# A change to a kernel

A Trainium2 kernel in raw Bass. Each change is traced through the code before it is run; then its result is given, and at the end why.

## The inputs

From the reference program:

~~~python
D_MODEL = 1024
BATCH = 1
SEQ = 512
DEPTH = 2
CHUNK = 64
N_MIXERS = 2
N_A = (DEPTH + 1) // 2
N_B = DEPTH // 2
D_RNN = D_MODEL
RG_BLOCKS = 4
RG_BW = D_RNN // RG_BLOCKS
CONV_W = 4
RG_C = 8.0
SB_HEADS = 16
SB_HEAD_DIM = D_MODEL // SB_HEADS
Q_BLOCK = 128
D_FF = int(math.ceil(8 * D_MODEL / 3 / 256) * 256)
RMS_EPS = 1e-6
DEPTH_2 = 1
GRID_W = 64
HEAD_DIM = 64
NA_HEADS = 8
NA_KH_MAX = 8
NA_KW = 16
NA_QBLK = 16
NA_BAND = 2 * NA_KW
NA_W = NA_HEADS * HEAD_DIM
GQA_HEADS = 8
GQA_KV_HEADS = 2
GQA_QBLK = 128
ROPE_THETA = 10000.0
GQA_Q_W = GQA_HEADS * HEAD_DIM
GQA_KV_W = GQA_KV_HEADS * HEAD_DIM
MEM_TOKENS = 256
MEM_HEADS = 4
MEM_HEAD_DIM = 128
MEM_W = MEM_HEADS * MEM_HEAD_DIM
N_BRANCH = 3
BRANCH_WIDTH = 512
GATE_W = N_BRANCH * D_MODEL
IN_W = 3 * NA_W + GQA_Q_W + 2 * GQA_KV_W + MEM_W + GATE_W
N_EXPERTS = 16
EC_CAPACITY_FACTOR = 2
D_FF_EXPERT = 1024
LN_EPS = 1e-5
DN_ALPHA = (2 * DEPTH_2) ** 0.25
DN_BETA = (8 * DEPTH_2) ** -0.25
NEG_INF = -1e30
def setup_inputs(seed=0):
    out = dict(first_inputs(seed))
    for name, value in second_inputs(seed + 1).items():
        if name != "x":
            out[name + "_2"] = value
    return out
def setup_inputs(seed=0):
    import zlib
    import numpy as np
    out = dict(_drawn_inputs(seed))
    spreads = {}
    factors = {'norm_mix_g': 2.92,
     'a_b_r': 8.0,
     'a_b_i': 8.0,
     'b_gate_2': 8.0,
     'na_rpb_2': 29.273,
     'gqa_q_gain_2': 8.0,
     'gqa_k_gain_2': 8.0,
     'ln2_b_2': 2.75}
    for name, (base, spread) in spreads.items():
        noise = np.random.default_rng([zlib.crc32(name.encode()), seed]).standard_normal(out[name].shape)
        drawn = base * np.exp(spread * noise) if base else spread * noise
        out[name] = __import__('jax').numpy.asarray(drawn.astype(out[name].dtype))
    for name, factor in factors.items():
        out[name] = (out[name] * factor).astype(out[name].dtype)
    return out
~~~

## The kernel

This version passes the check below. Parts that the changes do not touch are left out, as marked.

~~~python
import math
from collections import namedtuple
from contextlib import ExitStack
import numpy as np
import concourse.bass as bass
from concourse import mybir
F = mybir.dt.float32
R = mybir.dt.float32r
B16 = mybir.dt.bfloat16
ALU = mybir.AluOpType
ACT = mybir.ActivationFunctionType
AX = mybir.AxisListType
T = 512
D = 1024
DC = 8
FF = 2816
FH = 11
ALPHA = 2.0 ** 0.25
RMS_EPS = 1e-6
LN_EPS = 1e-5
NRAW = 6
NLATE = 4
NSPL = 3
AHEAD = 2
HALVES = 2 * NSPL
W11, T1, T2, W21, T3, W22, T4 = range(7)
NE = 16
CAP = 64
NEARLY = 10
NRING = 16
HALVED = (0, 1, 2)
SPARE = ((4, 23), (0, 39), (1, 39))
NBACK = 4
NGATE = 5
NWARM = 21
VEC = {}
# ... lines 37 to 42 left out
NVEC = _at
CST = {}
# ... lines 45 to 49 left out
NCST = _at
NORMS = (("gmix", 0), ("gffn", 0), ("gmix", 8), ("gffn", 8), ("gfin", 0))
OFF = (0, 512, 1024, 896)
WID = (512, 384, 256, 128)
BAND = (0, 8, 24, 32)
class Signal:
    def __init__(self, sem, known, step=1):
        self.sem, self.known, self.step, self.n, self.at = sem, known, step, 0, {}
    def did(self, *event):
        self.n += self.step
        self.at[event] = self.n
        return self.sem, self.step
    def also(self, *event):
        self.at[event] = self.n
    def __call__(self, *event):
        return self.sem, self.known[event] if self.known is not None else 1
Group = namedtuple("Group", "units total n rhs fresh k0")
Part = namedtuple("Part", "u first tiles ends")
class Order:
    def __init__(self):
        self.steps, self.units, self.groups = [], [], {}
        self.bank, self.before = {}, {}
        self.free, self.freed = list(range(8)), {}
        self.rounded, self.parted, self.first_unit = set(), set(), {}
    def add(self, *step):
        self.steps.append(step)
    def claim(self, *key):
        b = self.free.pop(0)
        self.bank[key], self.before[key] = b, self.freed.get(b)
    def release(self, key, signal, *event):
        b = self.bank[key]
        assert b not in self.free
        self.freed[b] = (signal, event)
        self.free.append(b)
    def only(self, *which):
        self.free = list(which)
    def unit(self, name, idx, tiles):
        self.units.append((name, idx, tiles))
        return len(self.units) - 1
    def group(self, key, units, rhs, fresh=False, n=T, k0=0):
        parts = [u if isinstance(u, Part) else Part(self.unit(*u), 0, u[2], True) for u in units]
        self.groups[key] = Group(parts, sum(p.tiles for p in parts), n, rhs, fresh, k0)
        self.claim(*key)
    def tiles(self, key, k0, k1):
        g, k = self.groups[key], 0
        for p in g.units:
            a, b = max(k, k0), min(k + p.tiles, k1)
            if a < b:
                if a == k and p.first == 0:
                    self.add("ahead", p.u)
                self.add("mm", key, a, b)
            k += p.tiles
    def lin(self, key, units, rhs, fresh=False, n=T, k0=0):
        self.group(key, units, rhs, fresh, n, k0)
        self.tiles(key, 0, self.groups[key].total)
    def lin_steps(self, key, units, rhs, done, fresh=False, n=T, size=4):
        self.group(key, units, rhs, fresh, n)
        total = self.groups[key].total
        for k in range(0, total, size):
            self.tiles(key, k, min(k + size, total))
            if k + size >= total:
                done()
            yield
    def last(self, key):
        return "g", *key
    def size(self, u):
        return 1 if self.units[u][0] == "st" else 2
# ... lines 117 to 130 left out
    def split(self, u):
        if u + 2 < len(self.units) and self.units[u + 2][0] == "st" and self.units[u][0] != "st":
            self.sums(*self.units[u + 2][1])
        name, idx, _ = self.units[u]
        if name != "st":
            if u not in self.parted:
                self.add("split_low" if u in self.rounded else "split", u)
            return
        self.add("split", u)
        if idx[2] == W21:
            self.add("sum", *idx[:2], T4)
            if (idx[1] + 1) % FH:
                self.sums(idx[0], idx[1] + 1, W11)
    def sums(self, layer, i, j):
        if j == W11:
            for t in (T1, T3, T2):
                self.add("sum", layer, i, t)
def step(gen, n=1):
    for _ in range(n):
        if gen is not None:
            next(gen, None)
def finish(gen):
    for _ in gen:
        pass
def rglru_order(o):
    def x(c):
        o.lin(("x", c), [("win", (8 + c,), 8)], "h")
    def x_scaled(c):
        o.add("x_scaled", c)
        o.release(("x", c), "scaled", "x", c)
    def gates(n):
        u = len(o.units)
        o.units.append(("wri", (n,), 8))
        o.add("ahead", u)
        for p in range(2):
            for w in range(2):
                o.claim("ri", n, p, w)
        o.add("gates", n, u)
    def sigmoid(n, p, w):
        o.add("sigmoid", n, p, w)
        o.release(("ri", n, p, w), "gate", "ri", n, p, w)
    def sigmoids(n):
        for p in range(2):
            for w in range(2):
                sigmoid(n, p, w)
    def gt(c):
        o.lin(("gt", c), [("win", (c,), 8)], "h")
    def gelu_in(c):
        o.add("gelu_in", c // 2, c % 2)
        o.release(("gt", c), "scaled", "gt", c)
    def scan(n):
        o.add("gelu", n)
        o.add("scan", n)
    def out(c, last):
        key = ("out", 0, c, "last") if last else ("out", 0, c)
        add_x(o, key, c)
        if last or c > 3:
            normal(o, 1, c)
# ... lines 189 to 263 left out
    def out_part(c):
        o.lin(("out", 0, c), [("wout", (c, slice(None), slice(0, 6)), 6)], "y", fresh=c == 0)
# ... lines 266 to 303 left out
def rest(o, n):
    o.claim("rs", n)
    o.add("rest", n)
    o.release(("rs", n), "root", "rs", n)
def add_x(o, key, c, mul=1.0):
    o.add("add_x", key, c, mul)
    o.release(key, "scaled" if key[0] == "d" else "xup", *key)
def normal(o, n, c):
    o.add("high", n, c)
    if n in (1, 3):
        o.add("differ" if c < 4 else "combine", n, c % 4)
    o.add("low", n, c)
    if n in (1, 3) and c > 3:
        o.add("combine_low", n, c % 4)
def ffn_order(o, layer, norm):
    for half in range(2):
        for f in range(FH):
# ... lines 321 to 325 left out
            def ahead(j):
                o.add("ahead", u + j)
            def product(j, k0=0, k1=4):
                o.add("product", layer, i, j, k0, k1)
            def tap(t):
                o.add("tap", layer, i, t)
            def late(what):
                if f:
                    o.add(what, layer, half, f - 1)
# ... lines 335 to 339 left out
            if i == 0:
# ... lines 341 to 343 left out
                tap("a")
                ahead(T2)
                product(T2, 0, 3)
                ahead(W21)
                product(W21, 3, 4)
                product(T1, 3, 4)
                tap("d")
                product(T2, 3, 4)
                tap("b")
                ahead(W22)
                product(W22)
                ahead(T3)
                product(T3)
                rest(o, norm - 1)
                tap("c")
            else:
                tap("a")
                ahead(T1)
                product(T1)
                late("silu_f")
                tap("d")
                ahead(T2)
                product(T2)
                late("mul_f")
                tap("b")
                ahead(W21)
                product(W21)
                late("high_f")
                ahead(T3)
                product(T3)
                late("low_f")
                tap("c")
                ahead(W22)
                product(W22)
            ahead(T4)
            product(T4)
            o.add("output_b", layer, i)
            o.release(("B", layer, i), "scaled", "b", layer, i)
        o.add("output_a", layer, i)
        o.release(("A", layer, i), "scaled", "a", layer, i)
        for what in ("silu_f", "mul_f", "high_f", "low_f"):
            o.add(what, layer, half, f)
        for c in range(DC):
            key = ("d", layer, half, c)
            o.lin(key, [("wd", (layer, half, c, slice(None), slice(0, 6)), 6),
                        ("wd", (layer, half, c, slice(None), slice(6, 11)), 5)], ("m", layer, half), fresh=c == 0)
            add_x(o, key, c)
            if half == 1:
# ... lines 392 to 396 left out
                def done(c=c, i=i):
                    if c == 0 and i == 0:
                        o.bank[("rs", 2)], o.before[("rs", 2)] = 0, at[0]
                        o.add("rest", 2)
                        at[0] = ("root", ("rs", 2))
                    o.add("qkv", c, i)
                    o.release(("qkv", c, i), "scaled", "qkv", c, i)
# ... lines 404 to 410 left out
            def done(c=c):
                add_x(o, ("out", 1, c), c)
# ... lines 413 to 419 left out
    def natural(c):
        o.claim("vn", c)
        o.add("vn", c)
        o.release(("vn", c), "turned", "vn", c)
    def values(c):
        o.claim("val", c)
        o.add("values", c)
        o.add("heads", c)
        o.release(("val", c), "lo", "o", c)
# ... lines 429 to 453 left out
    def halves():
        while added:
            normal(o, 3, added.pop(0))
# ... lines 457 to 473 left out
def mixer2_order(o):
    o.late = len(o.units)
# ... lines 476 to 486 left out
    def claim_out(*key):
        b = 6 + oring[0] % 2
        oring[0] += 1
        o.bank[key], o.before[key] = b, obank[b]
    def release_out(key, signal, *event):
        obank[o.bank[key]] = (signal, event)
    def natural(key):
        o.claim(*key)
        o.add("natural", key)
        o.release(key, "turned", *key)
    def gate(g, d, size=4):
        def done():
            o.add("gate2", g, d)
            o.release(("gate", g, d), "scaled", "gate", g, d)
        gates.add((g, d))
        yield from o.lin_steps(("gate", g, d), [("w2", (22 + 8 * g + d,), 8)], "h", done, size=size)
    def branch(g, d, size=4):
        def done():
            o.add("branch", g, d)
            o.release(("br", g, d), "gated", "br", g, d)
        if (g, d) not in gates:
            yield from gate(g, d, size)
        yield from o.lin_steps(("br", g, d), [("wbr", (g, d), 4)], ("yp", g), done, fresh=d == 0, size=size)
    def branches(g, size=4):
        for d in range(DC):
            yield from branch(g, d, size)
    def mem_query(h):
        def done():
            if h == 0:
                rest(o, 4)
                o.claim("floor")
                o.add("floor")
                o.release(("floor",), "roped", "floor")
            started[0] = h
            o.add("qm", h)
            o.release(("qm", h), "scaled", "qm", h)
        yield from o.lin_steps(("qm", h), [("w2", (18 + h,), 8)], "h", done, fresh=h == 0)
# ... lines 524 to 547 left out
        def done():
            if name == "k":
                o.add("rope_a", name)
                o.release(("rope", name), "scaled", "rope", name)
            else:
                o.add("query", name)
                o.release(("rope", name), "sq", "rope", name)
                o.add("exchange", name)
# ... lines 556 to 595 left out
        def score(u, k):
            key = ("ms", h, u)
            o.claim(*key)
            o.add("mem_score", h, u, k)
            o.release(key, "prob", *key)
        def turn(u, k):
            key = ("mt", h, u)
            o.claim(*key)
            o.add("mem_turn", h, u, k)
            o.release(key, "turn", *key)
            def values():
                claim_out("mo", h)
                o.add("mem_values", h)
                release_out(("mo", h), "lo", "b", 8 + h)
            return values if u == 3 else None
        return {"n": 4, "there": lambda: started[0] >= h, "score": score, "turn": turn}
    def values_gq():
        def done():
            o.add("vg")
            o.release(("vg",), "scaled", "vg")
        yield from o.lin_steps(("vg",), [("w2", (17,), 8)], "h", done)
        natural(("vgn",))
# ... lines 618 to 637 left out
        def score(u, k):
            for y in range(2):
                o.claim("gs", c, u, y)
            o.add("gqa_score", c, u)
            for y in range(2):
                o.release(("gs", c, u, y), "prob", "gs", c, u, y)
# ... lines 644 to 649 left out
            def values():
                if u == 1:
                    claim_out("go", c)
                o.add("gqa_values", c, u)
                if u == 3:
                    release_out(("go", c), "lo", "b", 4 + c)
# ... lines 656 to 660 left out
                def done(name=name):
                    o.add(name, c)
                    o.release((name, c), "scaled", name, c)
# ... lines 664 to 673 left out
        def score(u, k):
            for y in range(2):
                o.claim("ns", c, u, y)
            o.add("na_score", c, u)
            for y in range(2):
                o.release(("ns", c, u, y), "masked", "ns", c, u, y)
# ... lines 680 to 687 left out
            def values():
                if u == 0:
                    claim_out("no", c)
                o.add("na_values", c, u)
                if u == 3:
                    release_out(("no", c), "lo", "b", c)
# ... lines 694 to 696 left out
    def gqa_work():
        br = branches(2, 2)
        for c in range(1, 4):
            q = rope(f"q{c}", 12 + c, 2)
            for w in "qqqqbbqbbqbb" if c == 1 else "qqqqbbqbbqbbbb":
                step(q if w == "q" else br)
                yield
        yield from br
        yield from na_pairs[0]["qkv"]()
    def na_work():
        br = branches(1, 2)
        for c in range(1, 4):
            q = na_pairs[c]["qkv"]()
            for w in "qqqqqqqqqqqqbbbbqqbbbbbbbb":
                step(q if w == "q" else br)
                yield
        yield from br
        for d in range(2):
            yield from gate(0, d, 2)
# ... lines 716 to 755 left out
    def turned(tb):
        def run():
            for h in range(2):
                o.claim("xt", tb, h)
            o.add("x_turn", tb)
            o.release(("xt", tb, 0), "xnat", tb)
            o.release(("xt", tb, 1), "route", "xt", tb)
        return run
# ... lines 764 to 809 left out
    def gather(q, d):
        o.claim("ga", q, d)
        o.add("gather", q, d)
        o.release(("ga", q, d), "xs", q, d)
    def scatter(i, *tbs):
        for tb in tbs:
            for h in range(2):
                o.claim("sc", i, tb, h)
                o.add("scatter", i, tb, h)
                o.release(("sc", i, tb, h), "xup", "sc", i, tb, h)
    def back(c):
        if c == 0:
            o.add("ident")
        if c:
            o.claim("xb", c - 1)
            o.add("back_turn", c - 1)
            o.release(("xb", c - 1), "xup", "back", c - 1)
        if c < DC:
            o.claim("xr", c)
            o.add("back", c)
            o.release(("xr", c), "back", c)
    def carry(tb, *halves):
        for h in halves:
            o.claim("fin", tb, h)
            o.add("carry", tb, h)
# ... lines 835 to 879 left out
        def y_out(n):
            o.add("y_out", i, n)
            o.release(("y", i, n), "lo", "y2", i, n)
# ... lines 883 to 897 left out
    def scattered(h, *tbs):
        for tb in tbs:
            o.add("scatter", 7, tb, h)
# ... lines 901 to 918 left out
    def normed(tb):
        o.add("norm", 1, tb)
        o.release(("fin", tb, 0), "lnx", "x", 1, tb)
        if tb % 2 == 0:
            o.release(("fin", tb, 1), "lnx", "x", 1, tb, 1)
        for c in (0, 2):
            if tb % 2 == 0:
                o.claim("ot", tb // 2, c)
            o.add("out_turn", tb, c)
    def right(tb):
        o.add("norm_right", tb)
        o.release(("fin", tb, 1), "ln", "x", 1, tb)
        for c in (4, 6):
            o.claim("ot", tb // 2, c)
            o.add("out_turn", tb - 1, c)
            o.add("out_turn", tb, c)
# ... lines 935 to 944 left out
def whole_order():
    o = Order()
    rglru_order(o)
    ffn_order(o, 0, 2)
    sb_order(o)
    ffn_order(o, 1, 4)
    us = mixer2_order(o)
    o.n_dense = len(o.units)
    experts_order(o, us)
    o.settle()
    return o
def program(nc, I, OUT, plan, stop=None):
    o = whole_order()
    S = {}
    with ExitStack() as ctx:
        def sb(name, shape, dt=F, cx=None):
            return (cx or ctx).enter_context(nc.sbuf_tensor(name, shape, dt))
        def signal(name, step=1):
            S[name] = Signal(ctx.enter_context(nc.semaphore("s_" + name)), plan[name] if plan is not None else None, step)
            return S[name]
        PS = ctx.enter_context(nc.psum_tensor("PS", [128, 8, 512], F))
        X = sb("X", [128, DC, T])
        V = sb("V", [128, NVEC])
        C = sb("C", [128, NCST])
        LC = sb("LC", [128, 16])
        WRT = sb("WRT", [128, DC, NE])
        AF = sb("AF", [128, 4 * NE])
        PO = sb("PO", [128, 4 * NE])
        SM = sb("SM", [128, 16])
        PICK = sb("PICK", [128, 16])
        LV = sb("LV", [128, 1])
        dense = ExitStack()
        RS = sb("RS", [128, T], F, dense)
        ST = sb("ST", [128, T], F, dense)
        SQ = sb("SQ", [128, 2, T], F, dense)
        SA = sb("SA", [128, T], F, dense)
        HH = sb("HH", [128, DC, T], R, dense)
        HL = sb("HL", [128, DC, T], R, dense)
        RAW = [sb(f"RAW{i}", [128, 1024], F, dense) for i in range(NLATE)]
# ... lines 984 to 986 left out
        XT = sb("XT", [128, 2, 4, 256], F, dense)
        WH = [sb(f"WH{i}", [128, 1024], R, dense) for i in range(NSPL)]
        WL = [sb(f"WL{i}", [128, 1024], R, dense) for i in range(NSPL)]
        GX = sb("GX", [128, 2, T], F, dense)
# ... lines 991 to 994 left out
        YH = sb("YH", [128, DC, T], R, ph)
        YL = sb("YL", [128, DC, T], R, ph)
        XB = [sb(f"XB{i}", [128, T + 4], F, ph) for i in range(2)]
        XC = [sb(f"XC{i}", [128, T], F, ph) for i in range(4)]
        XCH = [sb(f"XCH{i}", [128, T], R, ph) for i in range(4)]
        XCL = [sb(f"XCL{i}", [128, T], R, ph) for i in range(4)]
        GG = [sb(f"GG{i}", [128, T], F, ph) for i in range(2)]
        RI = [sb(f"RI{i}", [128, 2, T], F, ph) for i in range(2)]
        pa = ExitStack()
        ON = sb("ON", [128, 128], F, pa)
        WM = sb("WM", [128, T], R, pa)
        pa.close()
        TA = [sb(f"TA{i}", [128, 3, T], F, ph) for i in range(2)]
        ph.close()
        MH, ML, G1, S1, U1 = [None] * 2, [None] * 2, [None] * 2, [None] * 2, [None] * 2
        SH, SO, NG = [None] * 2, [None] * 2, [None] * 2
# ... lines 1011 to 1022 left out
        OH = sb("OH", [128, DC, T], R, ph)
        OL = sb("OL", [128, DC, T], R, ph)
        QK = [sb(f"QK{i}", [128, 3, T], F, ph) for i in range(2)]
        VN = [sb(f"VN{i}", [128, T], F, ph) for i in range(2)]
        ZP = [sb(f"ZP{i}", [128, 1280], F, ph) for i in range(2)]
        WT = [sb(f"WT{i}", [128, 1280], F, ph) for i in range(2)]
        IB = sb("IB", [128, 256], B16, ph)
        ph.close()
        ph = ExitStack()
        YP = [sb(f"YP{i}", [128, 2, 4, T], R, ph) for i in range(2)]
        ACC = sb("ACC", [128, DC, T], F, ph)
        HB = sb("HB", [128, 24], F, ph)
        pa = ExitStack()
        pk = ExitStack()
        AT = sb("AT", [128, 4, T], F, pk)
        pk.close()
        VZ = sb("VZ", [128, 2, T], F, pa)
        KS = sb("KS", [128, 2, T], R, pa)
        pm = ExitStack()
        MKV = sb("MKV", [128, 4, 2, 256], F, pm)
        QM = sb("QM", [128, 2, T], F, pm)
        PM = [sb(f"PM{i}", [128, 256], F, pm) for i in range(3)]
        PT = [sb(f"PT{i}", [128, 2, T], F, pm) for i in range(2)]
# ... lines 1046 to 1048 left out
        PG = [sb(f"PG{i}", [128, T], F, pg) for i in range(4)]
        pg.close()
        pn = ExitStack()
        BM = [None] * 4
        NV, BI = [None] * 2, [None] * 2
# ... lines 1054 to 1058 left out
        NB = sb("NB", [128, 4, 256], F, pn)
# ... lines 1060 to 1064 left out
        GH = sb("GH", [128, DC, T], R, ph)
        GL = sb("GL", [128, DC, T], R, ph)
# ... lines 1067 to 1070 left out
        XF = sb("XF", [128, 4, D], F, pa)
        pa.close()
        XL = sb("XL", [128, 4, D], R, px)
        early = [sb(f"SL{i}", [128, 2048], F, px) for i in range(3)]
        XH = sb("XH", [128, 4, D], R, px)
        pa = ExitStack()
        WK = sb("WK", [64, 256], F, pa)
        UT = sb("UT", [128, 256], R, pa)
        CH = sb("CH", [128, 8 * NE], R, pa)
        PQ = sb("PQ", [128, 8 * NE], F, pa)
        LT = sb("LT", [128, T], F, pa)
        AP2 = sb("AP2", [128, 2, 2, 32], F, pa)
        T8 = sb("T8", [64, CAP + 1], F, pa)
        TB = sb("TB", [NE, CAP + 1], F, pa)
        TH = sb("TH", [NE, 1], F, pa)
        pa.close()
        XS = sb("XS", [128, DC, 256], F, px)
        PE = sb("PE", [128, 4, 256], R, px)
        HG = [sb("HG", [128, 512], F, px)[:, :], C[:, CST["ones"] + 2048:CST["ones"] + 2560]]
        HT = [t.rearrange("p (c n) -> p c n", n=128) for t in HG]
        late = [sb(f"SL{i}", [128, 2048], F, px) for i in (15, 10, 11)]
# ... lines 1092 to 1098 left out
        YOH = sb("YOH", [128, D], R, px)
        YOL = sb("YOL", [128, D], R, px)
        GT = [sb(f"GT{i}", [128, T], R, px) for i in range(2)]
        SL = early + late + once + x_slots
        assert CST["ones"] + 2560 == NCST and len(early) == NEARLY and len(SL) == NRING + len(SPARE)
        BN = sb("BN", [128, 4, 2, 6], F, px)
        MV = sb("MV", [128, 4, 2], F, px)
        SD = sb("SD", [128, 3, 4], F, px)
        GA = sb("GA", [128, 8], F, px)
        IR = sb("IR", [128, 128], R, px)
        px.close()
        d_vec, d_cst, d_out, d_end = (signal(n, 16) for n in ("d_vec", "d_cst", "d_out", "d_end"))
        d_x = [signal(f"d_x{i}", 16) for i in range(DC)]
        d_raw = [signal(f"d_raw{i}", 16) for i in range(NRAW)]
        d_mem = signal("d_mem", 16)
        d_pair = signal("d_pair", 16)
        d_bias = [signal(f"d_bias{i}", 16) for i in range(2)]
        d_slot = [signal(f"d_slot{i}", 16) for i in range(NRING + len(SPARE))]
        lin, red, att, tr, ex = (signal(n) for n in ("lin", "red", "att", "tr", "ex"))
        whs, hi, sq, root, gate, soft, prob, turn, silu, yout, xnat, lnx = (signal(n) for n in (
            "whs", "hi", "sq", "root", "gate", "soft", "prob", "turn", "silu", "yout", "xnat", "lnx"))
        wlo, summed, lo, rsv, scaled, conv, xup, turned, stick, smax, masked, gated, roped, route, xs, mul, ln = (
            signal(n) for n in ("wlo", "summed", "lo", "rsv", "scaled", "conv", "xup", "turned", "stick", "smax",
                                "masked", "gated", "roped", "route", "xs", "mul", "ln"))
        sa, pool, acc, xnl, back = (signal(n) for n in ("sa", "pool", "acc", "xnl", "back"))
        wsum, differ, comb, kept = (signal(n) for n in ("wsum", "differ", "comb", "kept"))
        def vec(n, i=0):
            return V[:, VEC[n] + i:VEC[n] + i + 1]
        def cst(n, a=0, w=128):
            return C[:, CST[n] + a:CST[n] + a + w]
        ident, ones, bones, anti = cst("ident"), cst("ones"), cst("bones"), cst("anti")
        MF = AT[:, :, :].rearrange("p a (b n) -> p (a b) n", n=256)
        MMH = YP[1][:, 0, :, :].rearrange("p a (b n) -> p (a b) n", n=256)
        MML = YP[1][:, 1, :, :].rearrange("p a (b n) -> p (a b) n", n=256)
        NQ = [AT[:, 2 - 2 * i:4 - 2 * i, :] for i in range(2)]
        VG, Z = VZ[:, 0, :], VZ[:, 1, :]
        VC = GX[:, 0, :]
        FLOOR = PO[:, 0:8]
        RQ = {f"q{c}": AF[:, 8 * (c % 2):8 * (c % 2) + 8] for c in range(4)}
        ROPE = {"k": (KS[:, 0, :], KS[:, 1, :])}
        for c in range(4):
            ROPE[f"q{c}"] = YP[1][:, 0, c, :], YP[1][:, 1, c, :]
        BEFORE = {"q0": "k", "q1": "q0", "q2": "q1", "q3": "q2"}
        NT = [t[:, :].rearrange("p (j n) -> p j n", n=128) for t in (ST, SA)]
        units, nu = o.units, len(o.units)
        fetch, fetch_of = [], {}
        for u, (name, idx, nt) in enumerate(units):
            if u == o.late:
                late_fetch = len(fetch)
            if name != "st":
                fetch_of[u] = len(fetch)
                fetch.append((u, name, idx, nt, u))
            elif idx[2] == W11:
                l, i, _ = idx
                for m, name, last in (("g", "wg", T4), ("u", "wu", W22), ("e", None, T4)):
                    fetch_of[m, l, i] = len(fetch)
                    fetch.append(((m, l, i), name, (l, i), 8, u + last))
        raw_of = {f[0]: n % NRAW if n < late_fetch else (n - late_fetch) % NLATE for n, f in enumerate(fetch)}
        before_in, last_by = [], {}
        for f in fetch:
            before_in.append(last_by.get(raw_of[f[0]]))
            last_by[raw_of[f[0]]] = f[4]
        held, holder = [], {}
        for u in range(nu):
# ... lines 1163 to 1165 left out
        def rows(tb, h):
            return X[:, 4 * h:4 * h + 4, 128 * tb:128 * tb + 128]
        def bank(*key):
            return PS[:, o.bank[key], :]
        def by_row(t):
            return t.rearrange("p (r c i) -> p r c i", r=8, c=4)
        def by_column(t):
            return t.rearrange("p (c n) -> p c n", c=4)[:, :, ::-1].rearrange("p c (r i) -> p r c i", i=16)
        def window(cb, t):
            return t.rearrange("p (r w) -> p r w", r=8)[:, :, BAND[cb]:BAND[cb] + 32]
        def heads_bank(h):
            return PS[:, 3 * h:3 * h + 3, :].rearrange("p a b -> p (a b)")
        def freed(*key):
            name, event = o.before[key]
            return S[name](*event)
# ... lines 1181 to 1204 left out
        def slot(i):
            return where[i]
        def split_slot(W, u):
            h = o.pos[u] % HALVES
            return W[h // 2][:, 512 * (h % 2):512 * (h % 2) + 512 * o.size(u)]
        def weights(l, i, which):
            m, x = {W11: ("g", 0), W21: ("g", 1), T4: ("g", 1), T1: ("u", 0), W22: ("u", 1), T3: ("e", 0), T2: ("e", 1)}[which]
            return RAW[raw_of[m, l, i]][:, 512 * x:512 * x + 512]
        def unscaled(u):
            name, idx, nt = units[u]
            return weights(*idx) if name == "st" else RAW[raw_of[u]][:, 0:nt * 128]
        def sp_program(e):
            e.dma_start(V[:, :], I["vec"]).then_inc(*d_vec.did())
            for n, (u, name, idx, nt, _) in enumerate(fetch):
# ... lines 1219 to 1222 left out
                if name is None:
                    _, l, i = u
                    for t, m in ((T3, "wu"), (T2, "wg")):
                        e.dma_start(weights(l, i, t).rearrange("p (a b) -> p a b", a=4), I[m][l, i][:, 0:4]).then_inc(
                            *d_raw[raw_of[u]].did(*u, *(() if t == T2 else (t,))))
                    continue
# ... lines 1229 to 1235 left out
                dst = (dst.rearrange("p (c a b) -> p c a b", c=4, a=2) if by_k or name == "wout" and isinstance(idx[0], slice)
                       else dst.rearrange("p (a b) -> p a b", a=nt))
                e.dma_start(dst, src).then_inc(*d_raw[raw_of[u]].did(*(u if isinstance(u, tuple) else (u,))))
            for n, i in enumerate(issue):
                j, src = slot(i), loads[i]
                if n == 0:
                    e.wait_ge(*lin(*o.last(("br", 0, DC - 1))))
                elif n == 7:
                    e.wait_ge(*lo("g", DC - 1))
# ... lines 1245 to 1267 left out
                if i < len(loads) - 4:
                    e.dma_start(SL[j][:, :], src).then_inc(*d_slot[j].did(i))
                else:
                    dst = SL[j][:, :].rearrange("p (e f n) -> p e f n", e=2, f=2)
                    e.dma_start(dst[:, 0], src[0]).then_inc(*d_slot[j].did(i, "first"))
                    e.dma_start(dst[:, 1], src[1]).then_inc(*d_slot[j].did(i))
            for half, c in ((0, 2), (0, 0), (0, 6), (0, 4), (1, 2), (1, 6)):
                t = slice(256 * half, 256 * half + 256)
# ... lines 1276 to 1278 left out
            e.wait_ge(*d_end(1, 4))
        def pool_program(e):
            e.memset(WM[:, :].bitcast(F), 1.0).then_inc(*pool.did("warm"))
            e.memset(ON[:, :], 1.0).then_inc(*pool.did("ones"))
            for i in range(2):
                e.memset(XB[i][:, 0:4], 0.0).then_inc(*pool.did("pad", i))
            for kind, *a in o.steps:
                if kind == "high" and a[0]:
                    pool_norm(e, *a)
                elif kind == "differ":
                    n, m = a
                    x_ready(e, n, m)
                    e.tensor_tensor(S1[n // 2][:, m // 2, 256 * (m % 2):256 * (m % 2) + 256], X[:, m, 0:256], X[:, m, 256:512],
                                    ALU.subtract).then_inc(*differ.did(n, m))
                elif kind == "sigmoid" and a[2] == 1:
                    n, p, _ = a
                    e.wait_ge(*gate("ri", n, p, 1))
                    e.tensor_tensor(RI[p][:, 1, :], RI[p][:, 1, :], XC[2 * (n % 2) + p][:, :], ALU.mult).then_inc(
                        *pool.did("ix", n, p))
# ... lines 1298 to 1307 left out
                elif kind == "na_bias":
# ... lines 1309 to 1315 left out
                    for p in range(2):
                        for r in range(8):
                            src = bass.AP(I["rpb"].tensor, (2 * c + p) * 465 + 31 * r, [[1, 16], [31, 8], [1, 48]])
                            dst = BI[c % 2][16 * r:16 * r + 16, p, :].rearrange("i (a w) -> i a w", a=8)
                            e.dma_start(dst, src).then_inc(*d_bias[c % 2].did(c, p, r))
                elif kind == "na_mask":
                    c, cb = a
# ... lines 1323 to 1336 left out
                    tb, = a
                    e.wait_ge(*tr("xt", tb, 1))
                    e.wait_ge(*hi("xh", tb))
                    e.tensor_tensor(XL[:, tb, :], XF[:, tb, :], XH[:, tb, :].bitcast(F), ALU.subtract).then_inc(
                        *xnl.did(tb))
                elif kind == "branch" and a[0] == 1:
                    _, d = a
                    e.wait_ge(*gated("br", 1, d))
                    e.tensor_tensor(ACC[:, d, :], ACC[:, d, :], GX[:, d % 2, :], ALU.add).then_inc(*acc.did(1, d))
        def dve_sum(e, l, i, which):
            u, dst = o.first_unit[l, i], weights(l, i, which)
            other = weights(l, i, {T1: W11, T3: W22, T2: T3, T4: T2}[which])
            if which in (T1, T3):
                for m in ("g", "u") if which == T1 else ("u", "e"):
                    e.wait_ge(*d_raw[raw_of[m, l, i]](m, l, i))
            elif which == T2:
                e.wait_ge(*wsum(l, i, T3))
            else:
                e.wait_ge(*wsum(l, i, T2))
                e.wait_ge(*wlo("u", u + W21))
            e.tensor_tensor(dst, dst, other, ALU.add).then_inc(*wsum.did(l, i, which))
        def pool_norm(e, n, c):
            e.wait_ge(*sq(n, c))
            if c == 0:
                e.tensor_copy(SA[:, :], SQ[:, 0, :]).then_inc(*sa.did(n, 0))
            else:
                e.wait_ge(*sa(n, c - 1))
                e.tensor_tensor(SA[:, :], SA[:, :], SQ[:, c % 2, :], ALU.add).then_inc(*sa.did(n, c))
        def x_ready(e, n, c):
            if n == 0:
                e.wait_ge(*d_x[c]())
            else:
                e.wait_ge(*xup(*((None, ("out", 0, c) if c > 3 else ("out", 0, c, "last"), ("d", 0, 1, c), ("out", 1, c) if c % 2 else ("out", 1, c, "last"),
                                  ("d", 1, 1, c))[n])))
        def act_split(e, u):
            name, idx, nt = units[u]
            n = nt * 128
            if name != "st":
                e.wait_ge(*d_raw[raw_of[u]](u))
            elif idx[2] in (W11, W21, W22):
                m = ("u" if idx[2] == W22 else "g", *idx[:2])
                e.wait_ge(*d_raw[raw_of[m]](*m))
            else:
                e.wait_ge(*wsum(*idx))
            for v in held[u]:
                e.wait_ge(*lin("u", v))
            e.activation(split_slot(WH, u)[:, 0:n], unscaled(u), ACT.Copy).then_inc(*whs.did("u", u))
        def act_softmax(e, key, P, Sc, k, scale, free):
            if free is not None:
                e.wait_ge(*free)
            e.wait_ge(*smax("m", *key))
            e.activation(P, Sc, ACT.Exp, bias=SM[:, 4 * k + 1:4 * k + 2], scale=scale,
                         accum_out=SM[:, 4 * k + 2:4 * k + 3]).then_inc(*prob.did(*key))
        def act_turn(e, key, dst, n):
            e.wait_ge(*tr(*key))
            e.activation(dst, bank(*key)[:, 0:128 * n].rearrange("p (j q) -> p j q", j=n), ACT.Copy).then_inc(
                *turn.did(*key))
        def act_program(e):
            for c in range(DC):
                e.dma_start(X[:, c, :], I["x"][:, c, :]).then_inc(*d_x[c].did())
            for kind, *a in o.steps:
# ... lines 1398 to 1424 left out
                elif kind == "tap":
                    l, i, t = a
                    z = i % 2
                    if i == 0:
                        e.wait_ge(*lo("s", 1 + 2 * l, 3))
                    e.wait_ge(*lin("u", o.first_unit[l, i] + {"a": W11, "d": T1, "b": T2, "c": T3}[t]))
                    dst = {"a": G1[l][:, z, 0:256], "d": S1[l][:, z, 0:256], "b": U1[l][:, z, 0:256],
                           "c": U1[l][:, z, 256:512]}[t]
                    e.activation(dst, bank("B" if t == "d" else "A", l, i)[:, 0:256], ACT.Copy).then_inc(*kept.did(t, l, i))
                elif kind == "squares":
                    e.dma_start(C[:, :], I["cst"]).then_inc(*d_cst.did("c"))
# ... lines 1436 to 1534 left out
                elif kind == "gate2":
                    g, d = a
                    G = ACC[:, d, :] if g == 2 else GX[:, d % 2, :]
# ... lines 1538 to 1561 left out
                elif kind == "query":
                    name, = a
                    e.wait_ge(*lin(*o.last(("rope", name))))
                    e.wait_ge(*lo("rope", BEFORE[name]))
                    e.activation(Z, bank("rope", name), ACT.Copy, scale=vec("qg")).then_inc(*root.did("raw", name))
# ... lines 1567 to 1572 left out
                elif kind == "query_norm":
                    name, = a
                    e.wait_ge(*roped("sum", name))
                    e.activation(RQ[name], RQ[name], ACT.Sqrt).then_inc(*root.did("rope", name))
                elif kind == "rope_d":
# ... lines 1578 to 1706 left out
                elif kind == "halves":
                    tb, = a
                    for h in range(2):
                        e.wait_ge(*xup("sc", 6, tb, h))
                        e.activation(XH[:, tb, 512 * h:512 * h + 512].rearrange("p (c t) -> p c t", c=4), rows(tb, h),
                                     ACT.Copy).then_inc(*hi.did("sum", tb, h))
                elif kind == "out" and a[1] % 4 == 0:
                    half, c = a
# ... lines 1715 to 1724 left out
        def dve_split(e, u):
            n = units[u][2] * 128
            wh, wl = (split_slot(W, u)[:, 0:n] for W in (WH, WL))
            e.wait_ge(*whs("u", u))
            e.tensor_tensor(wl, unscaled(u), wh.bitcast(F), ALU.subtract).then_inc(*wlo.did("u", u))
        def dve_low(e, dst, src, high, *event):
            e.wait_ge(*hi(*event))
            e.tensor_tensor(dst, src, high.bitcast(F), ALU.subtract).then_inc(*lo.did(*event))
        def dve_scaled(e, dst, src, done, event, m=1.0, r=None):
            r = RS[:, 0:T] if r is None else r
            e.wait_ge(*lin(*done))
            if m == 1.0:
                e.tensor_tensor(dst, src, r, ALU.mult).then_inc(*scaled.did(*event))
            else:
                e.scalar_tensor_tensor(out=dst, in0=src, scalar=m, in1=r, op0=ALU.mult, op1=ALU.mult).then_inc(
                    *scaled.did(*event))
        def dve_softmax_max(e, key, Sc, k, scale):
            m, nm = SM[:, 4 * k:4 * k + 1], SM[:, 4 * k + 1:4 * k + 2]
            if Sc is not None:
                e.wait_ge(*att(*key))
                e.tensor_reduce(m, Sc, AX.X, ALU.max).then_inc(*masked.did(*key))
            e.wait_ge(*masked(*key))
            e.tensor_scalar(nm, m, -scale, None, ALU.mult).then_inc(*smax.did("m", *key))
        def dve_softmax_div(e, key, P, k):
            su, ri = SM[:, 4 * k + 2:4 * k + 3], SM[:, 4 * k + 3:4 * k + 4]
            e.wait_ge(*prob(*key))
            e.reciprocal(ri, su).then_inc(*smax.did("r", *key))
            e.wait_ge(*smax("r", *key))
            e.tensor_scalar(P, P, ri, None, ALU.mult).then_inc(*smax.did("p", *key))
        def dve_program(e):
            for kind, *a in o.steps:
# ... lines 1756 to 1876 left out
                elif kind == "add_x":
                    key, c, m = a
                    if key == ("out", 0, c, "last"):
                        e.wait_ge(*xup("out", 0, c))
                    e.wait_ge(*lin(*o.last(key)))
                    if key[0] == "d":
                        _, l, half, _ = key
# ... lines 1884 to 1893 left out
                elif kind == "mul_f":
                    l, half, f = a
                    i = half * FH + f
                    U = U1[l][:, i % 2, :]
# ... lines 1898 to 1904 left out
                elif kind == "output_b":
                    l, i = a
                    G, U, P = (t[l][:, i % 2, :] for t in (G1, U1, S1))
                    e.wait_ge(*kept("c", l, i))
                    e.tensor_tensor(U[:, 256:512], P[:, 0:256], U[:, 256:512], ALU.subtract).then_inc(*comb.did("r22", l, i))
                    e.wait_ge(*lin("u", o.first_unit[l, i] + W22))
                    e.tensor_tensor(G[:, 0:256], bank("B", l, i)[:, 256:512], G[:, 0:256], ALU.add).then_inc(
                        *comb.did("r11", l, i))
# ... lines 1913 to 1916 left out
                elif kind == "output_a":
                    l, i = a
                    e.wait_ge(*lin("u", o.first_unit[l, i] + T4))
                    e.tensor_tensor(G1[l][:, i % 2, 256:512], bank("A", l, i)[:, 0:256], RS[:, 256:512], ALU.mult).then_inc(
                        *scaled.did("a", l, i))
# ... lines 1922 to 1987 left out
                elif kind == "mk":
                    h, = a
                    e.wait_ge(*lin(*o.last(("mk", h))))
                    e.tensor_copy(MKV[:, h, 0, :], bank("mk", h)[:, 0:256]).then_inc(*scaled.did("mk", h))
                elif kind == "mv_out":
# ... lines 1993 to 2004 left out
                elif kind == "gate2":
                    g, d = a
                    G = ACC[:, d, :] if g == 2 else GX[:, d % 2, :]
# ... lines 2008 to 2012 left out
                elif kind == "branch":
                    g, d = a
                    G = ACC[:, d, :] if g == 2 else GX[:, d % 2, :]
                    e.wait_ge(*gate("g", g, d))
                    e.wait_ge(*lin(*o.last(("br", g, d))))
                    e.scalar_tensor_tensor(out=G, in0=G, scalar=1.0, in1=bank("br", g, d), op0=ALU.add,
                                           op1=ALU.mult).then_inc(*gated.did("br", g, d))
# ... lines 2020 to 2053 left out
                elif kind == "query_norm":
# ... lines 2055 to 2057 left out
                    e.wait_ge(*red("rope", name))
                    e.tensor_tensor(RQ[name], bank("rope_n", name)[:, 0:8], FLOOR, ALU.add).then_inc(*roped.did("sum", name))
                    e.wait_ge(*root("rope", name))
                    e.reciprocal(RQ[name], RQ[name]).then_inc(*roped.did("rq", name))
# ... lines 2062 to 2072 left out
                elif kind == "gqa_score":
# ... lines 2074 to 2089 left out
                    for y in range(2):
                        P = PG[2 * (u % 2) + y][:, :]
# ... lines 2092 to 2105 left out
                elif kind == "nv":
                    c, = a
                    if c:
                        e.wait_ge(*tr("nvn", c - 1, 1))
                    e.wait_ge(*lin(*o.last(("nv", c))))
                    for cb in range(4):
                        e.tensor_tensor(NB[:, cb, :].rearrange("p (r w) -> p r w", r=8), window(cb, bank("nv", c)),
# ... lines 2113 to 2183 left out
                elif kind == "affinity":
# ... lines 2185 to 2191 left out
                    e.wait_ge(*prob("route"))
                    e.tensor_reduce(m4, lg, AX.X, ALU.add).then_inc(*route.did("sum"))
                    e.wait_ge(*route("sum"))
                    e.reciprocal(m4, m4).then_inc(*route.did("div"))
                    e.wait_ge(*route("div"))
# ... lines 2197 to 2325 left out
        def pe_product(e, l, i, j, k0, k1):
# ... lines 2327 to 2338 left out
            for k in range(k0, k1):
                if i == 0:
                    e.wait_ge(*(lo("h", n, k) if j == W11 else lo("h", n, 4 + k) if j in (W21, T4) else lo("s", n, k)))
                if j in (T1, T2, T3):
                    s = {T1: 0, T2: 1, T3: 2}[j]
# ... lines 2344 to 2382 left out
        def pe_turn(e, key, parts):
            for j, src in enumerate(parts):
                m = e.transpose(bank(*key)[:, 128 * j:128 * j + 128], src, ident)
                if j == len(parts) - 1:
                    m.then_inc(*tr.did(*key))
        def pe_program(e):
            for kind, *a in o.steps:
# ... lines 2390 to 2840 left out
                elif kind == "carry":
                    tb, h = a
                    out, cols = bank("fin", tb, h), slice(512 * h, 512 * h + 512)
                    e.wait_ge(*freed("fin", tb, h))
                    e.wait_ge(*lo("sum", tb, h))
                    e.matmul(out, IR[:, :], XH[:, tb, cols], start=True, stop=False, skip_group_check=True)
                    e.matmul(out, IR[:, :], XL[:, tb, cols], start=False, stop=False, skip_group_check=True)
# ... lines 2848 to 2865 left out
def _consts():
    c = np.zeros((128, NCST), np.float32)
    i = np.arange(128)
    def put(n, a):
        c[:, CST[n]:CST[n] + a.shape[1]] = a
# ... lines 2871 to 2894 left out
    put("iota", np.tile(np.arange(1, 65, dtype=np.float32), (128, 1)))
    return c
def _tiles(w):
    k, n = w.shape
    return np.ascontiguousarray(w.reshape(k // 128, 128, n // 128, 128).transpose(2, 1, 0, 3))
# ... lines 2900 to 2903 left out
    def put(n, v):
        vec[:, VEC[n]:VEC[n] + v.shape[1]] = v
# ... lines 2906 to 2943 left out
        "wg": np.stack([_tiles(w) for w in f["ffn_w_gate"]]),
        "wu": np.stack([_tiles(w) for w in f["ffn_w_up"]]),
# ... lines 2946 to 2957 left out
def _build(nc, arrays, plan, stop=None):
    aps = {n: nc.dram_tensor(f"in_{n}_dram", a.shape, mybir.dt.from_np(a.dtype), kind="ExternalInput").ap()
           for n, a in arrays.items()}
    out = nc.dram_tensor("out_dram", (DC, 128, T), F, kind="ExternalOutput").ap()
    return program(nc, aps, out, plan, stop)
def kernel(**inputs):
    import concourse.bacc as _bacc
    from concourse.bass_utils import run_bass_kernel_spmd as _run
    arrays = _layout(inputs)
    plan = _build(_bacc.Bacc("TRN2", target_bir_lowering=False, num_devices=1), arrays, None)
    nc = _bacc.Bacc("TRN2", target_bir_lowering=False, num_devices=1)
    _build(nc, arrays, plan)
    r = _run(nc, [{f"in_{n}_dram": a for n, a in arrays.items()}], core_ids=[0])
    got = r.results[0]["out_dram"]
    return np.ascontiguousarray(got.reshape(D, T).T)[None]
~~~

## The check

Each version is built for the chip and then run in the instruction-level simulator with its race detector on. The run must end, and the outputs must be finite and agree with the reference within bounds. A version can fail by a data race, a semaphore race, a deadlock, NaN or inf, wrong values, a read of memory that it has not written, or a refusal by the build. The simulator fills memory that was never written with NaN and refuses most reads of bytes that still belong to an earlier tile.

## Change 1, to the kernel above

~~~diff
--- before.py
+++ after.py
@@ -137,14 +137,16 @@
                 self.add("split_low" if u in self.rounded else "split", u)
             return
         self.add("split", u)
-        if idx[2] == W21:
+        if idx[2] == W11:
+            self.add("sum", *idx[:2], T2)
+        elif idx[2] == W22:
             self.add("sum", *idx[:2], T4)
-            if (idx[1] + 1) % FH:
-                self.sums(idx[0], idx[1] + 1, W11)
+        elif idx[2] == W21 and (idx[1] + 1) % FH:
+            self.sums(idx[0], idx[1] + 1, W11)
     def sums(self, layer, i, j):
         if j == W11:
-            for t in (T1, T3, T2):
-                self.add("sum", layer, i, t)
+            self.add("sum_in", layer, i, T1)
+            self.add("sum_in", layer, i, T3)
 def step(gen, n=1):
     for _ in range(n):
         if gen is not None:
@@ -360,21 +362,21 @@
                 tap("a")
                 ahead(T1)
                 product(T1)
-                late("silu_f")
                 tap("d")
                 ahead(T2)
                 product(T2)
-                late("mul_f")
+                late("silu_f")
                 tap("b")
                 ahead(W21)
                 product(W21)
-                late("high_f")
+                late("mul_f")
                 ahead(T3)
                 product(T3)
-                late("low_f")
+                late("high_f")
                 tap("c")
                 ahead(W22)
                 product(W22)
+                late("low_f")
             ahead(T4)
             product(T4)
             o.add("output_b", layer, i)
@@ -1121,6 +1123,7 @@
             signal(n) for n in ("wlo", "summed", "lo", "rsv", "scaled", "conv", "xup", "turned", "stick", "smax",
                                 "masked", "gated", "roped", "route", "xs", "mul", "ln"))
         sa, pool, acc, xnl, back = (signal(n) for n in ("sa", "pool", "acc", "xnl", "back"))
+        d_sum = {t: signal(f"d_sum{t}", 16) for t in (T1, T3)}
         wsum, differ, comb, kept = (signal(n) for n in ("wsum", "differ", "comb", "kept"))
         def vec(n, i=0):
             return V[:, VEC[n] + i:VEC[n] + i + 1]
@@ -1150,7 +1153,7 @@
                 fetch.append((u, name, idx, nt, u))
             elif idx[2] == W11:
                 l, i, _ = idx
-                for m, name, last in (("g", "wg", T4), ("u", "wu", W22), ("e", None, T4)):
+                for m, name, last in (("u", "wu", W22), ("e", None, T4), ("g", "wg", T4)):
                     fetch_of[m, l, i] = len(fetch)
                     fetch.append(((m, l, i), name, (l, i), 8, u + last))
         raw_of = {f[0]: n % NRAW if n < late_fetch else (n - late_fetch) % NLATE for n, f in enumerate(fetch)}
@@ -1285,6 +1288,8 @@
             for kind, *a in o.steps:
                 if kind == "high" and a[0]:
                     pool_norm(e, *a)
+                elif kind == "sum_in":
+                    pool_sum(e, *a)
                 elif kind == "differ":
                     n, m = a
                     x_ready(e, n, m)
@@ -1343,18 +1348,20 @@
                     _, d = a
                     e.wait_ge(*gated("br", 1, d))
                     e.tensor_tensor(ACC[:, d, :], ACC[:, d, :], GX[:, d % 2, :], ALU.add).then_inc(*acc.did(1, d))
+        def pool_sum(e, l, i, which):
+            m = ("u" if which == T1 else "e", l, i)
+            src = I["wg"][l, i][:, 0:4] if which == T1 else I["wu"][l, i][:, 4:8]
+            e.wait_ge(*d_raw[raw_of[m]](*m))
+            e.dma_start(weights(l, i, which).rearrange("p (a b) -> p a b", a=4), src, accum_op=ALU.add).then_inc(
+                *d_sum[which].did(l, i))
         def dve_sum(e, l, i, which):
             u, dst = o.first_unit[l, i], weights(l, i, which)
-            other = weights(l, i, {T1: W11, T3: W22, T2: T3, T4: T2}[which])
-            if which in (T1, T3):
-                for m in ("g", "u") if which == T1 else ("u", "e"):
-                    e.wait_ge(*d_raw[raw_of[m, l, i]](m, l, i))
-            elif which == T2:
-                e.wait_ge(*wsum(l, i, T3))
+            if which == T2:
+                e.wait_ge(*d_sum[T3](l, i))
             else:
                 e.wait_ge(*wsum(l, i, T2))
                 e.wait_ge(*wlo("u", u + W21))
-            e.tensor_tensor(dst, dst, other, ALU.add).then_inc(*wsum.did(l, i, which))
+            e.tensor_tensor(dst, dst, weights(l, i, T3 if which == T2 else T2), ALU.add).then_inc(*wsum.did(l, i, which))
         def pool_norm(e, n, c):
             e.wait_ge(*sq(n, c))
             if c == 0:
@@ -1377,7 +1384,7 @@
                 m = ("u" if idx[2] == W22 else "g", *idx[:2])
                 e.wait_ge(*d_raw[raw_of[m]](*m))
             else:
-                e.wait_ge(*wsum(*idx))
+                e.wait_ge(*(d_sum[idx[2]](*idx[:2]) if idx[2] in (T1, T3) else wsum(*idx)))
             for v in held[u]:
                 e.wait_ge(*lin("u", v))
             e.activation(split_slot(WH, u)[:, 0:n], unscaled(u), ACT.Copy).then_inc(*whs.did("u", u))
~~~

### Trace

1. Hunks in order.
 - `split`/`sums`: "sum T2" moves to the split of W11 and "sum T4" to the split of W22. T1 and T3 become "sum_in" steps, at the split of W21 of the previous i or two units ahead of the first W11.
 - `ffn_order`: `late(...)` calls each move one product or more later; G1, U1, S1, MH, ML are concerned.
 - New semaphores `d_sum[T1]`, `d_sum[T3]`, step 16, one per kind.
 - Fetch order of a block becomes u, e, g; slots are RAW, modulo 6.
 - `pool_program` handles "sum_in" through `pool_sum`: an accumulating DMA from DRAM into a RAW half.
 - `dve_sum` keeps T2 and T4 only.
 - `act_split` waits on `d_sum` for T1 and T3.

2. Values of the sums. `weights` puts W11, W21 in slot g, T1, W22 in u, and T3, T2 in e. The loads put wu[0:4] into T1 and T3, and wg[0:4] into T2. Old T1 = wu[0:4] + W11; new T1 adds `I["wg"][l, i][:, 0:4]`, the same data. Old T3 = wu[0:4] + W22; new T3 adds `I["wu"][l, i][:, 4:8]`, the same. T2 still adds T3, and T4 still adds T2 onto W21. The arithmetic is unchanged.

3. Legality. Both sides of the DMA are 128 x 4 x 128 fp32, with no cast and no PSUM. The Trainium skill's DMA page allows accumulate during DMA only on the GpSimd path, and `pool_program` is that engine. Each destination element is named once. The new operand is legal.

4. Does the accumulate start before its base data has landed? T1 waits `d_raw[...]("u", l, i)`. T3 waits `("e", l, i)`, recorded after the second of the two loads, so 32 increments cover both halves. The T2 sum then waits `d_sum[T3](l, i)`, and that DMA was issued after both e loads, so T2's bytes are there too. The removed DVE waits on g and u are no longer needed: neither W11 nor W22 is read on chip by these sums. Closed.

5. Are slots refilled too early? u is held until W22, after T1's split in unit order W11, T1, T2, W21, T3, W22, T4. e and g are held until T4; the T4 sum reads T2 before T4's split finishes. The exact SP wait is in lines left out (1219 to 1222), but `before_in` still names the right last unit for each.

6. Does the moved T4 sum damage W21? It waits `wlo("u", u + W21)`, and DVE's subtraction itself waited for ACT's read. T4's split is later than W22's split, so `wsum` is signalled by an earlier DVE step. Does moving T2 block T2's split? W11 is two units earlier, so no cycle arises. On Pool, "sum_in" for i waits for loads that reuse the slots of i-2, whose splits are earlier. No deadlock shows.

7. Do the later `late` steps collide with the taps of i+1, which reuse the parity of i-1? mul_f(i-1) now precedes `ahead(T3)` of i. low_f(i-1) precedes `ahead(T4)`, and the taps of i+1 come after that in the order of steps. The bodies of the high and low steps are left out, but the printed order leaves no obvious overlap. After the last f, all four steps still run.

8. Can a wait on `d_sum[T1]` be met by another block's increments? For i = 0 the wait is 16, for i = 1 it is 32, for i = 2 it is 48. All blocks of both layers share one semaphore. The question is whether the DMA for i+1 can be issued before the DMA for i has completed.
 - Pool issues T1(i), T3(i), T1(i+1), T3(i+1) in steps. No instruction of `pool_sum` waits on `d_sum`.
 - T1(i+1) waits only for load u(i+1). Its slot is six fetches back: u(i-1), whose last use is W22(i-1).
 - W22(i-1) comes three units before T1(i), the order being W22(i-1), T4(i-1), W11(i), T1(i). The only ACT wait on d_sum[T1] for i is at T1(i), so it lies after the event that frees the slot.
 - For i = 0 and 1, the six slots hold both blocks at once, and u(1) takes a slot of an earlier unit. Nothing there depends on T1(0).

9. Does some other chain close it? T1(i+1) is ordered after T1(i-1), because W22(i-1)'s split follows T1(i-1)'s on ACT. That gives distance two, not one. The SP queue issues g(i) before u(i+1), waiting on T4(i-2), which is older still. Norm work on Pool between blocks waits on `sq`, not on `d_sum`. Part of `pool_program` is left out, but no printed line between consecutive "sum_in" steps in the steady loop waits on the sum DMA.

10. Does the queue order them? The Trainium skill's DMA page says that completion is not FIFO and that two DMAs in flight sharing one semaphore can let an early wait pass, since some engines of the second finish before the last of the first. With T1(0) at 12 of 16 and T1(1) having contributed 4, ACT's wait for 16 passes while part of T1(0) is still unsummed. The same holds for `d_sum[T3]` and DVE's T2 sum: load e(i+1) is freed by T4(i-1), which also precedes T3(i)'s wait. `d_raw`, by contrast, is per slot, with each reuse behind a consumer.

11. Weighing. Values, legality, slots and the moved late steps close on printed lines. The remaining defect is one semaphore per kind for DMAs that may overlap from one block to the next. Nothing orders completion of block i before issue of block i+1, so the wait may be met by different increments. Typical timing may complete them in order, which leaves room for a pass if the detector treats one Pool queue as ordered. The expected first failure is a semaphore race on `d_sum`, early in the first feed-forward layer.

Verdict before the run: it fails with a semaphore race (chance of passing: 32 in 100).

### Result

The version failed with a semaphore race.

~~~text
SemaphoreRace: Activation (I-2034) waits for semaphore $180 s_d_sum1 >= 32, which can be met by Pool (I-1254) (incremented it to 32) and also by Pool (I-1261) (incremented it to 48): on hardware the wait may pass after either.
~~~

## Trying a fix

Step 10 found it: `s_d_sum1` is T1's semaphore; Activation's 32 belongs to block 1, Pool's 48 to block 2. Adjacent blocks need separate counts. One semaphore per RAW slot supplies them, because the refill follows the consumers. T3 has the same slip and is mended too.

~~~diff
--- before.py
+++ after.py
@@ -1124,5 +1124,5 @@
                                 "masked", "gated", "roped", "route", "xs", "mul", "ln"))
         sa, pool, acc, xnl, back = (signal(n) for n in ("sa", "pool", "acc", "xnl", "back"))
-        d_sum = {t: signal(f"d_sum{t}", 16) for t in (T1, T3)}
+        d_sum = [signal(f"d_sum{i}", 16) for i in range(NRAW)]
         wsum, differ, comb, kept = (signal(n) for n in ("wsum", "differ", "comb", "kept"))
         def vec(n, i=0):
@@ -1354,9 +1354,9 @@
             e.wait_ge(*d_raw[raw_of[m]](*m))
             e.dma_start(weights(l, i, which).rearrange("p (a b) -> p a b", a=4), src, accum_op=ALU.add).then_inc(
-                *d_sum[which].did(l, i))
+                *d_sum[raw_of[m]].did(l, i, which))
         def dve_sum(e, l, i, which):
             u, dst = o.first_unit[l, i], weights(l, i, which)
             if which == T2:
-                e.wait_ge(*d_sum[T3](l, i))
+                e.wait_ge(*d_sum[raw_of["e", l, i]](l, i, T3))
             else:
                 e.wait_ge(*wsum(l, i, T2))
@@ -1385,5 +1385,6 @@
                 e.wait_ge(*d_raw[raw_of[m]](*m))
             else:
-                e.wait_ge(*(d_sum[idx[2]](*idx[:2]) if idx[2] in (T1, T3) else wsum(*idx)))
+                m = ("u" if idx[2] == T1 else "e", *idx[:2])
+                e.wait_ge(*(d_sum[raw_of[m]](*idx) if idx[2] in (T1, T3) else wsum(*idx)))
             for v in held[u]:
                 e.wait_ge(*lin("u", v))
~~~

A slot holds one accumulated half at a time. Its next accumulate waits for a refill held, likely through `before_in`, until W22 or T4 of the old block is split, which is after every wait on the old sum. Hence a later increment follows the wait. Four semaphores are added to the failing version. The main risk is a second fault in the moved late steps, whose bodies are partly left out. Chance of passing: 83 in 100.

The patched version passed the check.

The check confirms that the patched version builds and ends without a race; it was not run on a chip. The patch cures the fault: it adds no wait and keeps both sums on DMA, so adjacent blocks may still overlap. It gives up four more semaphores. The T3 half was not tested alone. The forecast's "likely" is a guess at the left-out SP wait.

## Why change 1 failed

The deciding rule is the Trainium skill's DMA page: a DMA's 16 increments come from engines that finish independently, and completion is not FIFO. Before the change, T1 and T3 were summed on DVE, a strict FIFO queue, under `wsum`.

A chip may be harmed (not run): ACT could split a partly summed T1; the page reports stale data from such sharing.

The trace in hindsight. The forecast was right. Step 8 decided it, with the slot distance, and step 10 supplied the rule. The counts 16, 32 and 48, "three units" and "distance two" recount correctly.

Step 8's "Nothing there depends on T1(0)" is unproved. Pool's norm work before T1(1) waits on `sq`, likely signalled by ACT after T1(0)'s split, which would order that first pair. Step 10's example of T1(0) and T1(1) is therefore doubtful, and the message concerns the next pair.

The first result settles step 11's doubt whether one Pool queue counts as ordered: for these increments of one semaphore it does not. The T3 half of step 10 is not named by the message, and the patched version mends both kinds together. Steps 5, 7 and 9 rested partly on left-out lines; the pass shows no second fault behind them.

To carry over. When sums move from a compute engine to DMAs, count how many DMAs on one semaphore can be issued before the first is waited for. Here the slot reuse distance bounds that number. Where it is more than one, a later DMA's increment that the wait does not count is safe only if it is ordered after the wait or after the increments that the wait counts. Separate semaphores, as here, are one cure; a wait before the later DMA is issued is another, at the price of overlap.
